# A change to a kernel

A Trainium2 kernel in Tile. Each change is traced through the code before it is run; then its result is given, and at the end why.

## The inputs

From the reference program:

~~~python
D_MODEL = 1024
BATCH = 1
SEQ = 512
DEPTH = 2
N_EVEN = (DEPTH + 1) // 2
N_ODD = DEPTH // 2
EPS = 1e-6
NEG = -1e30
TINY = 1e-30
Q_BLOCK = 128
D_FF = 2816
NUM_BUCKETS = 32
MAX_DISTANCE = 2048
N_BIAS_COLS = 16
MLA_HEADS = 8
MLA_Q_RANK = 256
MLA_KV_RANK = 128
MLA_NOPE = 64
MLA_ROPE = 32
MLA_V = 64
MLA_QK_DIM = MLA_NOPE + MLA_ROPE
ROPE_THETA = 10000.0
DIL_PATTERNS = ((128, 1), (512, 4), (2048, 16))
DIL_HEADS_PER_GROUP = 4
DIL_HEADS = DIL_HEADS_PER_GROUP * len(DIL_PATTERNS)
DIL_HEAD_DIM = 64
DIL_BIAS_COL0 = 0
SWA_HEADS = 8
SWA_KV_HEADS = 2
SWA_HEAD_DIM = 64
SWA_WINDOW = 128
SWA_BIAS_COL0 = 0
NSA_HEADS = 8
NSA_KV_HEADS = 2
NSA_HEAD_DIM = 64
NSA_CMP_LEN = 32
NSA_CMP_STRIDE = 16
NSA_CMP_HIDDEN = 128
NSA_SLC_BLOCK = 64
NSA_TOP_N = 16
NSA_WINDOW = 512
NSA_FORCE = 1e6
NSA_BIAS_COL0 = 8
AB_MLA_COLS = MLA_Q_RANK + MLA_KV_RANK + MLA_ROPE
AB_DIL_COLS = 3 * DIL_HEADS * DIL_HEAD_DIM
AB_IN = AB_MLA_COLS + AB_DIL_COLS
CD_IN = CD_SWA_COLS + CD_NSA_COLS
~~~

The reference program's inputs, by name, type and shape:

~~~text
x: float32 [1, 512, 1024]
rel_bias: float32 [32, 16]
ffn1_norm: float32 [2, 1024]
ffn1_w_gate: float32 [2, 1024, 2816]
ffn1_w_up: float32 [2, 1024, 2816]
ffn1_w_down: float32 [2, 2816, 1024]
mix_norm: float32 [2, 1024]
ffn2_norm: float32 [2, 1024]
ffn2_w_gate: float32 [2, 1024, 2816]
ffn2_w_up: float32 [2, 1024, 2816]
ffn2_w_down: float32 [2, 2816, 1024]
ab_w_in: float32 [1, 1024, 2720]
mla_q_a_norm: float32 [1, 256]
mla_w_q_b: float32 [1, 256, 768]
mla_kv_a_norm: float32 [1, 128]
mla_w_kv_b: float32 [1, 128, 1024]
mla_q_norm: float32 [1, 96]
mla_k_norm: float32 [1, 96]
dil_q_norm: float32 [1, 64]
dil_k_norm: float32 [1, 64]
ab_w_out: float32 [1, 768, 1024]
cd_w_in: float32 [1, 1024, 2072]
swa_q_norm: float32 [1, 64]
swa_k_norm: float32 [1, 64]
swa_sinks: float32 [1, 8]
nsa_q_norm: float32 [1, 64]
nsa_k_norm: float32 [1, 3, 64]
nsa_cmp_pos: float32 [1, 2, 32, 64]
nsa_cmp_w1: float32 [1, 2, 2048, 128]
nsa_cmp_w2: float32 [1, 2, 128, 64]
cd_w_out: float32 [1, 1024, 1024]
~~~

## The kernel

This version passes the check below. Parts that the changes do not touch are left out, as marked.

~~~python
import math
from contextlib import ExitStack
import numpy as np
import concourse.bass as bass
import concourse.tile as tile
from concourse import mybir
F32 = mybir.dt.float32
F32R = mybir.dt.float32r
AF = mybir.ActivationFunctionType
OP = mybir.AluOpType
AX = mybir.AxisListType
T = 512
D = 1024
KT = D // 128
# ... lines 15 to 17 left out
EPS = 1e-6
CONSTS = ("perm", "imask", "cs", "rgain", "lgain", "dgain", "mgain", "sgain", "ngain", "sinks", "cpos", "cw2", "cbig", "cok")
# ... lines 20 to 22 left out
FAMS = {"F0": (256, (0, 4), 1, lambda d: (d >= 0) & (d <= 128)),
        "F1": (128, (4, 8), 4, lambda d: d >= 0),
        "F2": (128, (8, 12), 4, lambda d: (d >= 0) & (d % 4 == 0)),
# ... lines 26 to 33 stand in the diff
        self.tc, self.nc, self.A = tc, tc.nc, A
        self.pu = ctx.enter_context(tc.tile_pool(name="pu", bufs=1))
        self.pw = ctx.enter_context(tc.tile_pool(name="pw", bufs=1))
        self.pc = ctx.enter_context(tc.tile_pool(name="pc", bufs=1))
        self.sm = ctx.enter_context(tc.tile_pool(name="sm", bufs=1))
        self.pd = ctx.enter_context(tc.tile_pool(name="pd", bufs=1, space=bass.MemoryType.DRAM))
        self.pp = ctx.enter_context(tc.tile_pool(name="pp", bufs=1, space=bass.MemoryType.PSUM))
        nc, c = self.nc, self.pc
# ... lines 42 to 47 left out
        self.mhalf = c.tile([128, 1], F32, name="mhalf")
        nc.gpsimd.memset(self.mhalf, -0.5)
    def consts(self):
        nc, c, A = self.nc, self.pc, self.A
# ... lines 52 to 63 left out
    def u(self, tag, name, dt=F32):
        return self.pu.tile([128, 512], dt, name=name, tag=tag, bufs=UNITS[tag])
    def ps(self, tag, name, dt=F32):
        return self.pp.tile([128, 512], dt, name=name, tag=tag, bufs=BANKS[tag])
    def small(self, shape, name, bufs=2):
        return self.sm.tile(shape, F32, name=name, tag=name, bufs=bufs)
    def mid(self, shape, name):
        return self.sm.tile(shape, F32, name=name, tag="mid", bufs=4)
    def load(self, src):
        a, b = src.shape[1:]
        raw = self.pw.tile([128, a * b], F32, name="raw", tag="raw", bufs=3)
        self.nc.sync.dma_start(raw, src.rearrange("p a b -> p (a b)"))
        return raw
    def weight(self, src):
        nc = self.nc
        a, b = src.shape[1:]
        raw = self.load(src)
        hi = self.pw.tile([128, a * b], F32R, name="whi", tag="whi", bufs=2)
        lo = self.pw.tile([128, a * b], F32R, name="wlo", tag="wlo", bufs=2)
# ... lines 83 to 92 left out
    def mm3(self, p, terms):
        for n, (w, x) in enumerate(terms):
            self.nc.tensor.matmul(p, lhsT=w, rhs=x, start=n == 0, stop=n == len(terms) - 1)
    def split(self, src, hi, lo, scale=None):
        nc = self.nc
        if scale is None:
            nc.scalar.copy(hi, src)
            nc.vector.tensor_tensor(lo, src, hi.bitcast(F32), OP.subtract)
        else:
            nc.scalar.activation(hi, src, AF.Copy, scale=scale)
            nc.vector.scalar_tensor_tensor(lo, src, scale, hi.bitcast(F32), OP.mult, OP.subtract)
    def norm_tile(self, j, d):
        nc = self.nc
        x = self.x[d]
        hi, lo = self.u("xm", "xh", F32R), self.u("xm", "xl", F32R)
        self.split(x, hi, lo, self.gn[:, j, d:d + 1])
        self.xg.append((hi, lo))
        if d == 0:
            self.sq = self.u("z", "sqa")
            nc.gpsimd.tensor_tensor(self.sq, x, x, OP.mult)
        else:
            t = self.u("z", "sqt")
            nc.gpsimd.tensor_tensor(t, x, x, OP.mult)
            nc.gpsimd.tensor_tensor(self.sq, self.sq, t, OP.add)
# ... lines 117 to 129 left out
    def norm_bcast(self):
# ... lines 131 to 135 left out
        p = self.ps("t", "prb")
        nc.tensor.matmul(p, lhsT=self.ones, rhs=dg, start=True, stop=True)
        rb = self.u("z", "rb")
        nc.scalar.copy(rb, p)
        return rb
    def ffn(self, li, nj, out=None, setup=False):
        nc = self.nc
# ... lines 143 to 149 stand in the diff
                w = self.weights(gu[f], 4)
                pg, pu = self.ps("s", "pg"), self.ps("t", "pu")
                for p, o in ((pg, 0), (pu, 128)):
                    self.mm3(p, [(w[k][x][:, o:o + 128], xg[k][y]) for k in range(KT) for x, y in TERMS])
                if rb is None:
# ... lines 155 to 161 left out
                ah, al = self.u(atags[n], "ah", F32R), self.u(atags[n + 1], "al", F32R)
                self.split(tu, ah, al)
                a.append((ah, al))
            if setup and not half:
                self.consts()
# ... lines 167 to 173 stand in the diff
                    if nj is not None:
                        self.norm_tile(nj, d)
                    if out is not None:
                        nc.sync.dma_start(out[:, d, :], self.x[d])
    def load_x(self):
        nc = self.nc
        self.x, self.xg = [], []
        for d in range(KT):
# ... lines 182 to 186 left out
    def bias_build(self):
# ... lines 188 to 190 left out
        self.bias = {}
        for name, (c, cols, dist, ok) in FAMS.items():
# ... lines 193 to 197 left out
            for lo in range(0, m, 400):
                hi = min(lo + 400, m)
                w = hi - lo
                oh, mk, v = self.u("z", "oh"), self.u("z", "mk"), self.u("z", "bv")
# ... lines 202 to 206 left out
                nc.sync.dma_start(dr[:, :, lo:hi], v[:n, None, :w].to_broadcast([n, 128, w]))
    def bias_load(self, name, h0, n, dst):
        dr = self.bias[name]
        c = FAMS[name][0]
        m = c + 127
        src = bass.AP(tensor=dr.tensor, offset=dr.offset + h0 * 128 * m + 127,
                      ap=[[m - 1, 128], [128 * m, n], [1, c]])
        self.nc.sync.dma_start(dst.rearrange("p (h c) -> p h c", c=c), src)
# ... lines 215 to 221 stand in the diff
            w = self.weight(src[:, ks[0]:ks[-1] + 1])
            for i in range(4):
                for k in ks:
                    for a, b in TERMS:
                        self.nc.tensor.matmul(ps[i][:, :n], lhsT=sel(self.xg[k][b], i), rhs=w[a][:, k - k0],
# ... lines 227 to 250 stand in the diff
        nc.scalar.activation(s, s, AF.Exp, bias=st, scale=-1.0, accum_out=ss)
    def qk(self, d, q, terms, start, cols):
        for n, (a, b) in enumerate(terms):
            self.nc.tensor.matmul(d, lhsT=a[:, q * 128:(q + 1) * 128], rhs=b[:, cols[0]:cols[1]],
                                  start=start and n == 0, stop=n == len(terms) - 1, skip_group_check=True)
    def full_scores(self, terms, bias):
        st, ss = self.small([128, 4], "st", 4), self.small([128, 4], "ss", 4)
        b0, b1, b2 = (self.ps("s", "s%d" % n) for n in range(3))
# ... lines 259 to 266 stand in the diff
        return e, ss
# ... lines 268 to 304 stand in the diff
        half = lambda x, i: x[i // 2][:, (i % 2) * 256:(i % 2) * 256 + 256]
        e = [half(us, i) for i in range(4)]
        for i in range(4):
            k0 = max(i - 1, 0) * 128
            self.qk(half(banks, i), i, terms, i % 2 == 0, (k0, k0 + 256))
            if i % 2:
                for j in (i - 1, i):
                    d = half(banks, j)
                    if j == 0:
                        self.scores(d[:, 0:128], e[0][:, 128:256], bias[:, 128:256], st[0], ss[0], init)
                    else:
# ... lines 316 to 346 stand in the diff
        res = lambda x, i: x.rearrange("p (s a) -> p a s", a=4)[:, i, :]
        rn, rr = self.norm_scale(), self.norm_scale(res)
        zm = [self.u("z", "zm") for _ in range(4)]
        zr = self.small([128, 4, 32], "zr", 1)
        zqk = [[self.u("z", "zqk") for _ in range(4)] for _ in range(3)]
        zv = [[self.u("z", "zv") for _ in range(2)] for _ in range(3)]
        def put(dst, lo, w, i, p, r=rn):
            nc.scalar.activation(dst, p[:, lo:lo + w], AF.Copy, scale=r[:, i:i + 1])
# ... lines 355 to 367 left out
        def emit_qk(g, half):
            def em(i, p):
                put(zqk[g][i][:, half * 256:half * 256 + 256], 0, 256, i, p, rr)
            return em
        def emit_v(g):
            def em(i, p):
                put(zv[g][i // 2][:, (i % 2) * 256:(i % 2) * 256 + 256], 0, 256, i, p, rr)
            return em
# ... lines 376 to 421 stand in the diff
                nc.tensor.matmul(p[:, :32], lhsT=self.perm[:, 0, a], rhs=spm[:, a].rearrange("p i n -> p (i n)"),
                                 start=a == 0, stop=a == 3)
            nc.vector.tensor_copy(al[:, :, :, 1:3, :].rearrange("p i t g e -> p i t (g e)"),
                                  p[:, :32].rearrange("p (i t n) -> p i t n", i=4, t=2))
            mm = self.small([128, 4, 2], "mm")
            nc.vector.tensor_reduce(mm, al[:, :, 0].rearrange("p i g e -> p i e g"), AX.X, OP.min)
            dd = self.small([128, 4, 3, 2], "dd")
            nc.vector.tensor_tensor(dd, mm[:, :, None, :].to_broadcast([128, 4, 3, 2]), al[:, :, 0], OP.subtract)
# ... lines 430 to 434 left out
            nc.vector.tensor_tensor(dd, dd, mm[:, :, None, :].to_broadcast([128, 4, 3, 2]), OP.mult)
            p = self.ps("t", "pst")
            for a in range(4):
                nc.tensor.matmul(p[:, a * 16:a * 16 + 16], lhsT=self.perm[:, 1, a],
                                 rhs=dd[:, :, 1:3, :].rearrange("p i g e -> p i (g e)"),
                                 start=a == 0, stop=a == 3, skip_group_check=True)
            wm = self.mid([128, 4, 4, 4], "wm")
            nc.vector.tensor_tensor(wm, p[:, :64].rearrange("p (a i n) -> p a i n", a=4, i=4),
# ... lines 443 to 489 stand in the diff
        nat = lambda x, i: x[:, i * 128:(i + 1) * 128]
        ss = self.small([128, 3, 4], "lss", 1)
        for i in range(4):
            for n, v in enumerate((zm[i][:, 0:256], zm[i][:, 256:384], zr[:, i])):
                t = self.u("t", "sq")
                nc.vector.scalar_tensor_tensor(t[:, :v.shape[1]], v, 1.0, v, OP.mult, OP.mult,
                                               accum_out=ss[:, n, i:i + 1])
# ... lines 497 to 499 left out
        ssr = self.small([128, 4], "lssr", 1)
# ... lines 501 to 512 left out
        for n in range(2):
            for s in range(2):
                nc.vector.tensor_tensor(tab[:, n, s], self.cs[:, s],
                                        self.rgain[:, n, s, None, :].to_broadcast([128, 4, 32]), OP.mult)
        kr = self.small([128, 4, 32], "kr", 1)
        kt = self.mid([128, 4, 32], "krt")
        nc.vector.tensor_tensor(kr, zr, tab[:, 1, 0], OP.mult)
        nc.vector.tensor_tensor(kt[:, :, 0:16], zr[:, :, 16:32], tab[:, 1, 1, :, 0:16], OP.mult)
        nc.vector.tensor_tensor(kt[:, :, 16:32], zr[:, :, 0:16], tab[:, 1, 1, :, 16:32], OP.mult)
        nc.vector.tensor_tensor(kr, kr, kt, OP.add)
# ... lines 523 to 567 stand in the diff
                    h = 2 * pr + e
# ... lines 569 to 585 stand in the diff
        r = self.norm_scale()
        nat = lambda x, i: x[:, i * 128:(i + 1) * 128]
        two = lambda x, i: x[i // 2][:, (i % 2) * 256:(i % 2) * 256 + 256]
        zc = [self.u("z", "zc") for _ in range(4)]
        znq = [self.u("z", "znq") for _ in range(4)]
        znk = [self.u("z", "znk") for _ in range(2)]
        znv = [self.u("z", "znv") for _ in range(2)]
# ... lines 593 to 611 left out
        nc.scalar.activation(gate, gate, AF.Exp, scale=-1.0)
        nc.vector.tensor_scalar(gate, gate, 1.0, None, OP.add)
        nc.vector.reciprocal(gate, gate)
        gates = gate.rearrange("p i (h b) -> p i h b", b=3)
        kch, kcl, vbd = self.compress(zc)
# ... lines 617 to 623 stand in the diff
        for t in range(2):
            fu = [self.u("z", "fu") for _ in range(2)]
            fv = [f[:, :496].rearrange("p (m g c) -> p m g c", m=8, g=2) for f in fu]
            for g in range(2):
                p = self.ps("t", "pct")
# ... lines 629 to 631 left out
                for l in range(2):
                    es = slice(64 * l, 64 * l + 64)
# ... lines 634 to 660 left out
        jk, ss = self.mid([64, 64], "kcj"), self.small([64, 1], "kcs", 1)
        nc.vector.tensor_copy(kc[:, 0], p[:64, :64])
        nc.vector.scalar_tensor_tensor(jk, kc[:, 0], 1.0, kc[:, 0], OP.mult, OP.mult, accum_out=ss)
        nc.vector.tensor_scalar(ss, ss, 1.0 / 64, EPS, OP.mult, OP.add)
        nc.gpsimd.tensor_tensor(ss, ss, self.mhalf[:64], OP.pow)
        nc.vector.tensor_scalar(kc[:, 1], kc[:, 0], ss, None, OP.mult)
        nc.vector.tensor_copy(kc[:, 0], kc[:, 1])
        p = self.ps("t", "pkt")
        nc.tensor.transpose(p[:, :64], kc.rearrange("p a e -> p (a e)"), self.ident[:64, :64])
# ... lines 670 to 678 stand in the diff
            nc.vector.tensor_copy(y, gl[1][:, g, None, :].to_broadcast([128, 4, 32]))
            p = self.ps("t", "pvc")
            nc.tensor.matmul(p[:, :64], lhsT=y.rearrange("p a c -> p (a c)"), rhs=self.cw2[:, 1], start=True,
                             stop=True)
# ... lines 683 to 696 stand in the diff
    def stack_t(self, st, h):
        p = self.ps("t", "pqt", F32R)
        self.transposes(p, [((128, i * 128), st[i][:, h * 128:(h + 1) * 128]) for i in range(4)])
        q = self.u("qk", "qst", F32R)
        self.nc.scalar.copy(q, p.bitcast(F32))
        return q
# ... lines 703 to 737 stand in the diff
                for h in range(4):
                    o = i * 128 + h * 32
                    for n, k in enumerate((kch, kcl)):
                        nc.tensor.matmul(p[:, o:o + 32], lhsT=qs[h][:, i * 128:(i + 1) * 128],
                                         rhs=k[:, g * 32:g * 32 + 32], start=i == 0 and h == 0 and n == 0,
                                         stop=n == 1, skip_group_check=True)
            e = self.u("e", "ec")
            ev = e.rearrange("p (i h c) -> p i h c", i=4, h=4)
            pv = p.rearrange("p (i h c) -> p i h c", i=4, h=4)
# ... lines 747 to 751 left out
            nc.vector.tensor_tensor(ev, ev, m[:, :, :, None].to_broadcast([128, 4, 4, 32]), OP.subtract)
            nc.scalar.activation(e, e, AF.Exp, scale=-1.0)
            for i in range(4):
                nc.vector.tensor_tensor(ev[:, i], ev[:, i], self.cok[:, i, None, :].to_broadcast([128, 4, 32]),
                                        OP.mult)
            nc.vector.tensor_reduce(m, ev, AX.X, OP.add)
            nc.vector.tensor_scalar(m, m, 1e-30, None, OP.max)
# ... lines 759 to 768 stand in the diff
                    self.bias_load("F4", 4 * g + h, 1, nb)
                    for b in range(2):
                        ex, sm = self.full_scores([(qs[h], ks[b][0]), (qs[h], ks[b][1])], nb)
# ... lines 772 to 797 stand in the diff
                self.bias_load("F3", 4 * g + 2 * j, 2, nb)
                for f in range(2):
                    h = 4 * g + 2 * j + f
                    q = self.stack_t(st, 2 * j + f)
                    s = self.small([128, 3, 4], "ws", 4)
                    col = lambda n: [s[:, n, i:i + 1] for i in range(4)]
                    ex = self.band_scores([(q, k[0]), (q, k[1])], nb[:, f * 256:f * 256 + 256], col(0), col(1),
                                          self.sinks[:, 1, h:h + 1])
                    nc.scalar.activation(s[:, 2], s[:, 0], AF.Exp, bias=self.sinks[:, 0, h:h + 1], scale=1.0)
                    nc.vector.tensor_tensor(s[:, 1], s[:, 1], s[:, 2], OP.add)
# ... lines 808 to 818 stand in the diff
    u = up.reshape(KT, 128, NF, 128).transpose(2, 1, 0, 3)
    d = down.reshape(2, HF, 128, KT, 128).transpose(0, 3, 2, 1, 4)
    return np.concatenate([g, u], -1), d
def pack(i):
    A = {}
    A["xT"] = i["x"][0].T.reshape(KT, 128, T).transpose(1, 0, 2)
# ... lines 825 to 836 left out
    oh, mk = [], []
    for c, _, dist, ok in FAMS.values():
# ... lines 839 to 865 left out
    A["qb"] = i["mla_w_q_b"][0].reshape(2, 128, 2, 384).transpose(2, 1, 0, 3)
    kv = i["mla_w_kv_b"][0].reshape(128, 2, 4, 2, 64).transpose(1, 0, 3, 2, 4)
    A["kvb"] = kv.reshape(2, 128, 1, 512)
    A["lgain"] = np.concatenate([i["mla_q_a_norm"][0], i["mla_kv_a_norm"][0]]).reshape(3, 128).T
    qg, kg = i["mla_q_norm"][0], i["mla_k_norm"][0]
    one = np.ones(32, f32)
    A["mgain"] = np.stack([np.concatenate([qg[:64], one]), np.concatenate([kg[:64], one])], 1)
# ... lines 873 to 879 stand in the diff
    for n, t in enumerate(([kc, vc], [nq[:, :256]], [nq[:, 256:]], [ks, kw], [vs, vw, ng], [sq[:, :256]],
                           [sq[:, 256:]], [sk, sv])):
        t = np.concatenate(t, 1)
        A["cd%d" % n] = t.reshape(KT, 128, t.shape[1]).transpose(1, 0, 2)
# ... lines 884 to 886 left out
    A["cpos"] = i["nsa_cmp_pos"][0].reshape(2, 16, 128).transpose(2, 0, 1)
    A["cw1"] = i["nsa_cmp_w1"][0].reshape(2, 16, 128, 128).transpose(0, 2, 1, 3)
    A["cw2"] = i["nsa_cmp_w2"][0].transpose(1, 0, 2)
    tok = np.arange(4)[None, :, None] * 128 + p[:, None, None]
    c = np.arange(32)[None, None, :]
# ... lines 892 to 898 stand in the diff
        t = Trunk(ctx, tc, A)
# ... lines 900 to 911 left out
    A = {k[3:]: nc.dram_tensor(k, v.shape, mybir.dt.from_np(v.dtype), kind="ExternalInput").ap()
         for k, v in arrays.items()}
# ... lines 914 to 919 left out
~~~

## The check

Each version is built for the chip and then run in the instruction-level simulator with its race detector on. The run must end, and the outputs must be finite and agree with the reference within bounds. A version can fail by a data race, a semaphore race, a deadlock, NaN or inf, wrong values, a read of memory that it has not written, or a refusal by the build. The simulator fills memory that was never written with NaN and refuses most reads of bytes that still belong to an earlier tile. Tile gives a tile its slot at its first write; tiles of one tag take their slots in the order in which the code first writes them, while other ready work may be reordered; a deadlock over slots is found when the kernel is built. The race detector takes semaphore waits and drains, with what follows from them, as order. Queue order serves between TensorE's matmuls and transposes, except in the row-tile case below; on another engine it does not order a compute instruction's write after an earlier compute instruction's read, whatever the distance. It also counts as data races, when nothing orders them, two engines on one PSUM bank and 32-partition quadrant, reads included; two matmuls from different row tiles of one tiling mode into one bank and quadrant; and two Pool instructions in which different Q7 cores both read or both write the same 16 partitions, the cores being counted from each operand's start partition. A wait on an engine's compute instruction covers its earlier compute instructions. Most reads of SBUF or PSUM bytes last written under another tensor's name are refused, padding included.

## Change 1, to the kernel above

~~~diff
--- before.py
+++ after.py
@@ -26,8 +26,8 @@
         "F3": (256, (0, 8), 1, lambda d: (d >= 0) & (d < 128)),
         "F4": (512, (8, 16), 1, lambda d: d >= 0)}
 FOFF = dict(zip(FAMS, np.cumsum([0] + [f[0] + 127 for f in FAMS.values()]).tolist()))
-UNITS = {"x": 8, "xm": 16, "z": 26, "o": 8, "qk": 8, "e": 8, "t": 8}
-BANKS = {"s": 3, "t": 3, "o": 2}
+UNITS = {"x": 8, "xm": 16, "z": 26, "o": 8, "qk": 6, "e": 9, "t": 6}
+BANKS = {"s": 3, "t": 2, "o": 1, "z": 2}
 TERMS = ((0, 0), (1, 0), (0, 1))
 class Trunk:
     def __init__(self, ctx, tc, A):
@@ -143,7 +143,7 @@
         gu, dn = self.A["gu"][li], self.A["dn"][li]
         xg, rb = self.xg, None
         self.xg = []
-        atags = ["o"] * 8 + ["qk"] * 8 + ["e"] * 6
+        atags = ["o"] * 8 + ["e"] * 9 + ["qk"] * 5
         for half in range(2):
             a = []
             for f in range(half * HF, (half + 1) * HF):
@@ -167,7 +167,7 @@
                 self.bias_build()
             for d in range(KT):
                 w = self.weights(dn[half, d], 6)
-                p = self.ps("o", "py")
+                p = self.ps("z", "py")
                 self.mm3(p, [(w[f][i], a[f][j]) for f in range(HF) for i, j in TERMS])
                 nc.vector.scalar_tensor_tensor(self.x[d], p, 0.5, self.x[d], OP.mult, OP.add)
                 if half:
@@ -215,7 +215,7 @@
     def proj(self, src, sel, emit):
         n = src.shape[2]
         self.turn = not getattr(self, "turn", False)
-        ps = [self.ps(t, "pz") for t in ("ttto" if self.turn else "ssso")]
+        ps = [self.ps(t, "pz") for t in ("zztt" if self.turn else "ssso")]
         per = 1024 // n
         for k0 in range(0, KT, per):
             ks = range(k0, min(k0 + per, KT))
@@ -227,24 +227,41 @@
                                               start=k == 0 and a == b, stop=k == KT - 1 and b == 1)
                 if ks[-1] == KT - 1:
                     emit(i, ps[i][:, :n])
-    def head_norm(self, z, dst=None):
-        nc = self.nc
-        h, w = z.shape[1:]
-        t = self.u("t", "sq")
-        tv = t[:, :h * w].rearrange("p (a b) -> p a b", a=h)
-        nc.scalar.activation(tv, z, AF.Square)
-        r = self.small([128, 8], "hr", 4)[:, :h]
-        nc.vector.tensor_reduce(r, tv, AX.X, OP.add)
+    def head_norm(self, zs, dst=None):
+        nc = self.nc
+        h, w = zs[0].shape[1:]
+        r = self.small([128, 4, 8], "hr", 3)[:, :, :h]
+        for i, z in enumerate(zs):
+            t = self.u("t", "sq")
+            tv = t[:, :h * w].rearrange("p (a b) -> p a b", a=h)
+            if i % 2:
+                nc.scalar.activation(tv, z, AF.Square)
+            else:
+                nc.gpsimd.tensor_tensor(tv, z, z, OP.mult)
+            nc.vector.tensor_reduce(r[:, i], tv, AX.X, OP.add)
         self.rsq(r, r, w)
-        if dst is None:
-            nc.vector.tensor_tensor(z, z, r[:, :, None].to_broadcast([128, h, w]), OP.mult)
-        else:
-            nc.vector.tensor_tensor(dst, z[:, :, None, :].to_broadcast([128, h, 2, w]),
-                                    r[:, :, None, None].to_broadcast([128, h, 2, w]), OP.mult)
+        for i, z in enumerate(zs):
+            if dst is None:
+                nc.vector.tensor_tensor(z, z, r[:, i, :, None].to_broadcast([128, h, w]), OP.mult)
+            else:
+                nc.vector.tensor_tensor(dst[i], z[:, :, None, :].to_broadcast([128, h, 2, w]),
+                                        r[:, i, :, None, None].to_broadcast([128, h, 2, w]), OP.mult)
     def transposes(self, p, blocks):
         for o, s in blocks:
             self.nc.tensor.transpose(p[:o[0], o[1]:o[1] + 128], s,
                                      self.identr if s.dtype == F32R else self.ident)
+    def copy(self, dst, src, scale=None):
+        nc = self.nc
+        self.flip = not getattr(self, "flip", False)
+        if self.flip:
+            if scale is None:
+                nc.scalar.copy(dst, src)
+            else:
+                nc.scalar.activation(dst, src, AF.Copy, scale=scale)
+        elif scale is None:
+            nc.vector.tensor_copy(dst, src)
+        else:
+            nc.vector.tensor_scalar(dst, src, scale, None, OP.mult)
     def scores(self, sp, s, nbias, st, ss, init=3e38):
         nc = self.nc
         nc.vector.tensor_tensor_reduce(s, sp, nbias, 1.0, init, OP.add, OP.min, st)
@@ -259,8 +276,10 @@
         dst = [b0[:, 0:256], b0[:, 256:512], b1[:, :384], b2]
         u0, u1, u2 = (self.u("e", "e%d" % n) for n in range(3))
         e = [u0[:, 0:128], u0[:, 256:512], u1[:, :384], u2]
+        least = 256 if terms[0][0].dtype == F32R else 0
         for i in (3, 2, 0, 1):
-            self.qk(dst[i], i, terms, i != 1, (0, max(256, 128 * (i + 1))))
+            w = max(least, 128 * (i + 1))
+            self.qk(dst[i][:, :w], i, terms, i != 1, (0, w))
             for j in ((), (0, 1), (2,), (3,))[i]:
                 w = 128 * (j + 1)
                 self.scores(dst[j][:, :w], e[j], bias[:, 512 - w:], st[:, j:j + 1], ss[:, j:j + 1])
@@ -268,37 +287,33 @@
     def scale_rows(self, e, w):
         self.nc.gpsimd.tensor_scalar(e, e, w, 1.0, OP.mult, OP.mult)
     def pt(self, blocks):
-        nc = self.nc
         p = self.ps("t", "pt")
-        self.transposes(p, [((128, o), v) for o, v in blocks])
-        lo, hi = blocks[0][0], blocks[-1][0] + 128
-        h, l = self.u("t", "th", F32R), self.u("t", "tl", F32R)
-        if lo:
-            nc.gpsimd.memset(h[:, :lo].bitcast(F32), 0.0)
-            nc.gpsimd.memset(l[:, :lo].bitcast(F32), 0.0)
-        self.split(p[:, lo:hi], h[:, lo:hi], l[:, lo:hi])
-        return h, l
-    def pv(self, o, terms, first, last):
-        terms = [(v[x], t[y][:, f:g], q) for v, t, (f, g), q in terms for x, y in TERMS]
-        for n, (v, m, q) in enumerate(terms):
-            self.nc.tensor.matmul(o[:, q:q + m.shape[1]], lhsT=v, rhs=m, start=first and n == 0,
-                                  stop=last and n == len(terms) - 1, skip_group_check=True)
+        self.transposes(p, [((128, n * 128), v) for n, v in enumerate(blocks)])
+        t = self.u("t", "th")
+        n = len(blocks) * 128
+        self.copy(t[:, :n], p[:, :n])
+        return t
+    def pv(self, o, v, t, start, stop):
+        self.nc.tensor.matmul(o, lhsT=v, rhs=t, start=start, stop=stop, skip_group_check=True)
     def full_pv(self, o, v, e, rs, first, last):
         for i in range(4):
             self.scale_rows(e[i], rs[:, i:i + 1])
         blk = lambda j, i: e[i][:, j * 128:(j + 1) * 128]
-        a = self.pt([(128 * i, blk(0, i)) for i in range(4)])
-        self.pv(o, [(v[0], a, (0, 512), 0)], first, False)
-        b = self.pt([(128 * i - 128, blk(1, i)) for i in range(1, 4)])
-        self.pv(o, [(v[1], b, (0, 384), 128)], False, False)
-        c = self.pt([(128, blk(3, 3)), (256, blk(2, 2)), (384, blk(2, 3))])
-        self.pv(o, [(v[2], c, (256, 512), 256), (v[3], c, (0, 256), 256)], False, last)
-    def band_pv(self, o, v, e, first, last):
+        a = self.pt([blk(0, i) for i in range(4)])
+        self.pv(o, v[0], a, first, False)
+        b = self.pt([blk(1, i) for i in range(1, 4)])
+        self.pv(o[:, 128:], v[1], b[:, 0:384], False, False)
+        c = self.pt([blk(2, 2), blk(2, 3), blk(3, 3)])
+        self.pv(o[:, 256:], v[2], c[:, 0:256], False, False)
+        self.pv(o[:, 384:], v[3], c[:, 256:384], False, last)
+    def band_pv(self, o, v, e, last):
         blk = lambda j, i: e[i][:, 128:256] if i == j else e[i][:, 0:128]
-        a = self.pt([(0, blk(0, 0)), (128, blk(0, 1)), (256, blk(1, 1)), (384, blk(1, 2))])
-        self.pv(o, [(v[0], a, (0, 256), 0), (v[1], a, (256, 512), 128)], first, False)
-        b = self.pt([(128, blk(3, 3)), (256, blk(2, 2)), (384, blk(2, 3))])
-        self.pv(o, [(v[2], b, (256, 512), 256), (v[3], b, (0, 256), 256)], False, last)
+        a = self.pt([blk(0, 0), blk(0, 1), blk(1, 1), blk(1, 2)])
+        self.pv(o[:, 0:256], v[0], a[:, 0:256], True, False)
+        self.pv(o[:, 128:384], v[1], a[:, 256:512], False, False)
+        b = self.pt([blk(2, 2), blk(2, 3), blk(3, 3)])
+        self.pv(o[:, 256:512], v[2], b[:, 0:256], False, False)
+        self.pv(o[:, 384:512], v[3], b[:, 256:384], False, last)
     def band_scores(self, terms, bias, st, ss, init=3e38):
         banks = [self.ps("s", "s0"), self.ps("s", "s1")]
         us = [self.u("e", "e0"), self.u("e", "e1")]
@@ -316,31 +331,35 @@
                         self.scores(d, e[j], bias, st[j], ss[j], init)
         return e
     def tile_scores(self, terms, bias, st, ss):
-        banks = [self.ps("s", "s0"), self.ps("s", "s1")]
-        u = self.u("e", "e0")
+        nc = self.nc
+        p, u = self.ps("s", "s0"), self.u("e", "e0")
         e = [u[:, i * 128:(i + 1) * 128] for i in range(4)]
         for i in range(4):
-            k0 = min(i, 2) * 128
-            self.qk(banks[i // 2][:, (i % 2) * 256:(i % 2) * 256 + 256], i, terms, i % 2 == 0, (k0, k0 + 256))
-            if i % 2:
-                for j in (i - 1, i):
-                    f = (j % 2) * 256 + (128 if j == 3 else 0)
-                    self.scores(banks[j // 2][:, f:f + 128], e[j], bias, st[j], ss[j])
+            self.qk(p[:, i * 128:(i + 1) * 128], i, terms, i == 0, (i * 128, (i + 1) * 128))
+        for i in range(4):
+            nc.vector.tensor_tensor_reduce(e[i], p[:, i * 128:(i + 1) * 128], bias, 1.0, 3e38, OP.add, OP.min,
+                                           st[:, i:i + 1])
+        mx = self.small([128, 4], "mx")
+        nc.vector.tensor_scalar(mx, st, -1.0, None, OP.mult)
+        uv = u.rearrange("p (i k) -> p i k", i=4)
+        nc.gpsimd.tensor_tensor(uv, uv, mx[:, :, None].to_broadcast([128, 4, 128]), OP.add)
+        nc.scalar.activation(u, u, AF.Exp, scale=-1.0)
+        nc.vector.tensor_reduce(ss, uv, AX.X, OP.add)
         return e
-    def out_proj(self, src, feats, nj):
+    def out_proj(self, src, feats, nj, tag="o"):
         self.xg = []
         nf = len(feats)
-        fs = []
-        for f in feats:
-            h, l = self.u("qk", "oh", F32R), self.u("e", "ol", F32R)
-            self.split(f, h, l)
-            fs.append((h, l))
         for d in range(KT):
             w = self.weights(src[d], nf)
-            p = self.ps("o", "py")
-            self.mm3(p, [(w[f][a], fs[f][b]) for f in range(nf) for a, b in TERMS])
+            p = self.ps("z", "py")
+            self.mm3(p, [(w[f][a], feats[f][b]) for f in range(nf) for a, b in TERMS])
             self.nc.vector.tensor_tensor(self.x[d], p, self.x[d], OP.add)
-            self.norm_tile(nj, d)
+            if nj is not None:
+                self.norm_tile(nj, d)
+    def feature(self, o, tag):
+        h, l = self.u(tag, "oh", F32R), self.u(tag, "ol", F32R)
+        self.split(o, h, l)
+        return h, l
     def mix0(self, nj):
         nc, A = self.nc, self.A
         nat = lambda x, i: x[:, i * 128:(i + 1) * 128]
@@ -376,46 +395,43 @@
         for g in (1, 2):
             for n, em in enumerate((emit_qk(g, 0), emit_qk(g, 1), emit_v(g))):
                 self.proj(A["abp%d" % (3 * g - 3 + n)], res, em)
-        fd = self.dilated(zqk, zv)
-        fm = self.latent(zm, zr)
-        self.out_proj(A["abo"], fm + fd, nj)
+        f = self.dilated(zqk, zv) + self.latent(zm, zr)
+        self.out_proj(A["abo0"], f[:4], None)
+        self.out_proj(A["abo1"], f[4:], nj)
     def dilated(self, zqk, zv):
         nc = self.nc
         feats = []
+        mk = self.imask
         for g in range(3):
-            for i in range(4):
-                self.head_norm(zqk[g][i].rearrange("p (h e) -> p h e", h=8))
-        mk = self.imask
+            self.head_norm([z.rearrange("p (h e) -> p h e", h=8) for z in zqk[g]])
         for pr in range(2):
             b0, b1 = self.u("z", "b0"), self.u("z", "b1")
             self.bias_load("F0", 2 * pr, 2, b0)
             self.bias_load("F1", 2 * pr, 2, b1[:, 0:256])
             self.bias_load("F2", 2 * pr, 2, b1[:, 256:512])
             al = self.small([128, 4, 2, 3, 2], "al")
-            sp = self.small([128, 4, 8], "sp")
+            sp = self.small([128, 8, 4], "sp")
             ex = {}
             for g in range(3):
                 pq, pk = self.ps("t", "pqt"), self.ps("t", "pkt")
                 self.transposes(pq, [((128, i * 128), zqk[g][i][:, pr * 128:pr * 128 + 128]) for i in range(4)])
                 self.transposes(pk, [((128, i * 128), zqk[g][i][:, 256 + pr * 128:384 + pr * 128])
                                      for i in range(4)])
-                qh, ql, kh, kl = (self.u("qk", n, F32R) for n in ("qth", "qtl", "kth", "ktl"))
-                self.split(pq, qh, ql)
-                self.split(pk, kh, kl, self.dgain[:, 0:1])
+                q, k = self.u("qk", "qt"), self.u("qk", "kt")
+                self.copy(q, pq)
+                self.copy(k, pk, self.dgain[:, 0:1])
                 for e in range(2):
                     es = slice(64 * e, 64 * e + 64)
-                    terms = [(qh[es], kh[es]), (qh[es], kl[es]), (ql[es], kh[es])]
                     if g == 0:
-                        ex[g, e] = self.band_scores(terms, b0[:, e * 256:e * 256 + 256],
+                        ex[g, e] = self.band_scores([(q[es], k[es])], b0[:, e * 256:e * 256 + 256],
                                                     [al[:, i, 0, 0, e:e + 1] for i in range(4)],
                                                     [al[:, i, 1, 0, e:e + 1] for i in range(4)])
                     else:
                         n = 2 * (g - 1) + e
-                        ex[g, e] = self.tile_scores(terms, b1[:, n * 128:n * 128 + 128],
-                                                    [sp[:, i, n:n + 1] for i in range(4)],
-                                                    [sp[:, i, 4 + n:5 + n] for i in range(4)])
+                        ex[g, e] = self.tile_scores([(q[es], k[es])], b1[:, n * 128:n * 128 + 128], sp[:, n],
+                                                    sp[:, 4 + n])
             spm = self.mid([128, 4, 4, 8], "spm")
-            nc.vector.tensor_tensor(spm, sp[:, :, None, :].to_broadcast([128, 4, 4, 8]),
+            nc.vector.tensor_tensor(spm, sp.rearrange("p n a -> p a n")[:, :, None, :].to_broadcast([128, 4, 4, 8]),
                                     mk[:, None, :, None].to_broadcast([128, 4, 4, 8]), OP.mult)
             p = self.ps("t", "pst")
             for a in range(4):
@@ -443,47 +459,23 @@
                                     mk[:, None, :, None].to_broadcast([128, 4, 4, 4]), OP.mult)
             wp = self.small([128, 4, 4], "wp")
             nc.vector.tensor_reduce(wp, wm.rearrange("p a i n -> p a n i"), AX.X, OP.add)
-            v0 = []
-            for n in range(2):
-                hl = [self.u("xm", "pv", F32R) for _ in range(2)]
-                dst = []
-                for v in hl:
-                    w = v[:, :384].rearrange("p (a b e) -> p a b e", a=2, b=3)
-                    nc.gpsimd.memset(w[:, :, 1].bitcast(F32), 0.0)
-                    dst.append(w[:, :, 0:3:2])
-                self.split(zv[0][n].rearrange("p (a h e) -> p a h e", a=2, e=64)[:, :, 2 * pr:2 * pr + 2], *dst)
-                v0 += [[v[:, ii * 192:ii * 192 + 192] for v in hl] for ii in range(2)]
             o = self.ps("o", "po")
+            val = lambda g, i, e: zv[g][i // 2][:, (i % 2) * 256 + pr * 128 + e * 64:
+                                               (i % 2) * 256 + pr * 128 + e * 64 + 64]
             for e in range(2):
+                oe = o[64 * e:64 * e + 64]
                 for i in range(4):
                     x = ex[0, e][i]
                     self.scale_rows(x[:, 128:256] if i == 0 else x, dd[:, i, 0, e:e + 1])
-                self.band_pv(o, [[x[:, 64 * e:64 * e + 128] for x in v] for v in v0], ex[0, e], e == 0, e == 1)
-            oc = self.u("o", "oc")
-            nc.scalar.copy(oc, o)
-            ob = [self.ps("s", "po1"), self.ps("s", "po2")]
-            for g in (1, 2):
-                vh, vl = self.u("xm", "dvh", F32R), self.u("xm", "dvl", F32R)
-                for n in range(2):
-                    self.split(zv[g][n].rearrange("p (a c) -> p a c", a=2)[:, :, pr * 128:pr * 128 + 128],
-                               *(v[:, n * 256:n * 256 + 256].rearrange("p (a c) -> p a c", a=2) for v in (vh, vl)))
-                for e in range(2):
+                self.band_pv(oe, [val(0, i, e) for i in range(4)], ex[0, e], False)
+                for g in (1, 2):
                     for i in range(4):
                         self.scale_rows(ex[g, e][i], wp[:, i, (g - 1) * 2 + e:(g - 1) * 2 + e + 1])
-                for b in range(2):
-                    t = self.pt([((2 * ii + e) * 128, ex[g, e][2 * b + ii]) for ii in range(2) for e in range(2)])
-                    for ii in range(2):
-                        i = 2 * b + ii
-                        self.pv(ob[b], [([v[:, i * 128:(i + 1) * 128] for v in (vh, vl)], t,
-                                         (ii * 256, ii * 256 + 256), ii * 256)], g == 1 and ii == 0, g == 2)
-            ocv = oc.rearrange("p (s a) -> p a s", a=4)
-            for b in range(2):
-                for e in range(2):
-                    es = slice(64 * e, 64 * e + 64)
-                    nc.vector.tensor_tensor(ocv[es, 2 * b:2 * b + 2],
-                                            ob[b][es].rearrange("p (a e s) -> p a e s", a=2, e=2)[:, :, e],
-                                            ocv[es, 2 * b:2 * b + 2], OP.add)
-            feats.append(oc)
+                    t = self.pt(ex[g, e])
+                    for i in range(4):
+                        self.pv(oe.rearrange("p (s a) -> p a s", a=4)[:, i], val(g, i, e),
+                                t[:, i * 128:(i + 1) * 128], False, g == 2 and i == 3)
+            feats.append(self.feature(o, "o"))
         return feats
     def latent(self, zm, zr):
         nc, A = self.nc, self.A
@@ -523,45 +515,44 @@
         cmask = self.u("z", "cmask")
         nc.sync.dma_start(cmask, A["cmask"])
         feats = []
+        heads = lambda x, w: x[:, :4 * w].rearrange("p (h e) -> p h e", h=4)
         for half in range(2):
             wq, wkv = self.weight(A["qb"][half]), self.weight(A["kvb"][half])
-            qn, kn, vv = [], [], []
+            qn, kn, vv = [], [], [self.u("xm", "vv") for _ in range(2)]
+            s8, r8 = self.small([128, 4, 8], "ms"), self.small([128, 4, 8], "mr")
             for i in range(4):
-                pq, pk = self.ps("o", "pq"), self.ps("o", "pk")
+                pq, pk = self.ps("z", "pq"), self.ps("z", "pk")
                 self.mm3(pq[:, :384], [(nat(lat[k][b], i), wq[a][:, k]) for k in range(2) for a, b in TERMS])
                 self.mm3(pk, [(nat(lat[2][b], i), wkv[a][:, 0]) for a, b in TERMS])
-                heads = lambda x, w: x[:, :4 * w].rearrange("p (h e) -> p h e", h=4)
                 q, k = self.u("xm", "qn"), self.u("xm", "kn")
-                s8, r8 = self.small([128, 8], "ms"), self.small([128, 8], "mr")
-                nc.scalar.activation(q[:, :384], pq[:, :384], AF.Square)
-                nc.vector.tensor_reduce(s8[:, :4], heads(q, 96), AX.X, OP.add)
-                nc.scalar.activation(k[:, :256], pk[:, :256], AF.Square)
-                nc.vector.tensor_reduce(s8[:, 4:], heads(k, 64), AX.X, OP.add)
-                nc.vector.tensor_scalar(r8[:, :4], s8[:, :4], 1.0 / 96, EPS, OP.mult, OP.add)
-                nc.vector.tensor_scalar(r8[:, 4:], s8[:, 4:], ssr[:, i:i + 1], 1.0 / 96, OP.add, OP.mult)
-                nc.gpsimd.tensor_tensor(r8, r8, self.mhalf.to_broadcast([128, 8]), OP.pow)
                 qv, kv = heads(q, 96), heads(k, 96)
-                nc.vector.tensor_tensor(qv, heads(pq, 96), r8[:, :4, None].to_broadcast([128, 4, 96]), OP.mult)
-                nc.vector.tensor_tensor(kv[:, :, :64], heads(pk, 64), r8[:, 4:, None].to_broadcast([128, 4, 64]),
+                nc.scalar.copy(q[:, :384], pq[:, :384])
+                nc.scalar.copy(kv[:, :, :64], heads(pk, 64))
+                nc.vector.tensor_copy(vv[i // 2][:, (i % 2) * 256:(i % 2) * 256 + 256], pk[:, 256:])
+                t = self.u("t", "sq")
+                nc.gpsimd.tensor_tensor(heads(t, 96), qv, qv, OP.mult)
+                nc.vector.tensor_reduce(s8[:, i, :4], heads(t, 96), AX.X, OP.add)
+                t = self.u("t", "sq")
+                nc.gpsimd.tensor_tensor(heads(t, 64), kv[:, :, :64], kv[:, :, :64], OP.mult)
+                nc.vector.tensor_reduce(s8[:, i, 4:], heads(t, 64), AX.X, OP.add)
+                nc.vector.tensor_scalar(r8[:, i, 4:], s8[:, i, 4:], ssr[:, i:i + 1], 1.0 / 96, OP.add, OP.mult)
+                qn.append(qv)
+                kn.append(kv)
+            nc.vector.tensor_scalar(r8[:, :, :4], s8[:, :, :4], 1.0 / 96, EPS, OP.mult, OP.add)
+            nc.gpsimd.tensor_tensor(r8, r8, self.mhalf[:, :, None].to_broadcast([128, 4, 8]), OP.pow)
+            for i in range(4):
+                qv, kv = qn[i], kn[i]
+                nc.vector.tensor_tensor(qv, qv, r8[:, i, :4, None].to_broadcast([128, 4, 96]), OP.mult)
+                nc.vector.tensor_tensor(kv[:, :, :64], kv[:, :, :64], r8[:, i, 4:, None].to_broadcast([128, 4, 64]),
                                         OP.mult)
                 nc.gpsimd.tensor_tensor(kv[:, :, 64:], kr[:, i, None, :].to_broadcast([128, 4, 32]),
-                                        r8[:, 4:, None].to_broadcast([128, 4, 32]), OP.mult)
+                                        r8[:, i, 4:, None].to_broadcast([128, 4, 32]), OP.mult)
                 t = self.mid([128, 4, 32], "rp")
                 bc = lambda s, a, b: tab[:, 0, s, i, None, a:b].to_broadcast([128, 4, b - a])
                 nc.gpsimd.tensor_tensor(t[:, :, 0:16], qv[:, :, 80:96], bc(1, 0, 16), OP.mult)
                 nc.gpsimd.tensor_tensor(t[:, :, 16:32], qv[:, :, 64:80], bc(1, 16, 32), OP.mult)
                 nc.gpsimd.tensor_tensor(qv[:, :, 64:], qv[:, :, 64:], bc(0, 0, 32), OP.mult)
                 nc.gpsimd.tensor_tensor(qv[:, :, 64:], qv[:, :, 64:], t, OP.add)
-                hl = [self.u("xm", n, F32R) for n in ("vh", "vl")]
-                dst = []
-                for v in hl:
-                    w = v[:, :384].rearrange("p (a b e) -> p a b e", a=2, b=3)
-                    nc.gpsimd.memset(w[:, :, 1].bitcast(F32), 0.0)
-                    dst.append(w[:, :, 0:3:2])
-                self.split(pk[:, 256:].rearrange("p (a b e) -> p a b e", a=2, b=2), *dst)
-                qn.append(qv)
-                kn.append(kv)
-                vv.append(hl)
             for pr in range(2):
                 o = self.ps("o", "po")
                 for e in range(2):
@@ -569,17 +560,16 @@
                     pq, pk = self.ps("t", "pqt"), self.ps("t", "pkt")
                     self.transposes(pq, [((96, i * 128), qn[i][:, h]) for i in range(4)])
                     self.transposes(pk, [((96, i * 128), kn[i][:, h]) for i in range(4)])
-                    qh, ql, kh, kl = (self.u("qk", n, F32R)[:96] for n in ("qth", "qtl", "kth", "ktl"))
-                    self.split(pq[:96], qh, ql, self.mgain[:, 0:1])
-                    self.split(pk[:96], kh, kl)
-                    ex, sm = self.full_scores([(qh, kh), (qh, kl), (ql, kh)], cmask)
+                    q, k = self.u("qk", "qt")[:96], self.u("qk", "kt")[:96]
+                    self.copy(q, pq[:96], self.mgain[:, 0:1])
+                    self.copy(k, pk[:96])
+                    ex, sm = self.full_scores([(q, k)], cmask)
                     rs = self.small([128, 4], "rs")
                     nc.vector.reciprocal(rs, sm)
-                    b = pr * 192 + e * 64
-                    self.full_pv(o, [[x[:, b:b + 128] for x in v] for v in vv], ex, rs, e == 0, e == 1)
-                oc = self.u("o", "oc")
-                nc.scalar.copy(oc, o)
-                feats.append(oc)
+                    self.full_pv(o[64 * e:64 * e + 64],
+                                 [vv[i // 2][:, (i % 2) * 256 + h * 64:(i % 2) * 256 + h * 64 + 64] for i in range(4)],
+                                 ex, rs, True, True)
+                feats.append(self.feature(o, "o" if half == 0 else "z"))
         return feats
     def mix1(self, nj):
         nc, A = self.nc, self.A
@@ -617,7 +607,8 @@
         fn = self.selected(znq, [two(znk, i) for i in range(4)], [two(znv, i) for i in range(4)], gates, kch, kcl,
                            vbd)
         fs = self.window(zsq, [two(zskv, i) for i in range(4)])
-        self.out_proj(A["cdo"], fs + fn, nj)
+        self.out_proj(A["cdo0"], fn, None)
+        self.out_proj(A["cdo1"], fs, nj)
     def compress(self, zc):
         nc, A = self.nc, self.A
         gl = []
@@ -670,9 +661,8 @@
         kch = self.sm.tile([128, 64], F32R, name="kch", tag="kch", bufs=1)
         kcl = self.sm.tile([128, 64], F32R, name="kcl", tag="kcl", bufs=1)
         self.split(p[:, :64], kch, kcl, self.ngain[:, 1:2])
-        vh, vl = self.u("z", "vbh", F32R), self.u("z", "vbl", F32R)
-        nc.gpsimd.memset(vh.bitcast(F32), 0.0)
-        nc.gpsimd.memset(vl.bitcast(F32), 0.0)
+        vb = self.u("z", "vb")
+        nc.gpsimd.memset(vb, 0.0)
         vbd = {}
         for g in range(2):
             y = self.mid([128, 4, 32], "gr")
@@ -683,14 +673,14 @@
             for h in range(4):
                 rs = slice(32 * h, 32 * h + 32)
                 o = (2 * g + h // 2) * 128 + (h % 2) * 64
-                self.split(p[rs, :64], vh[rs, o:o + 64], vl[rs, o:o + 64])
+                nc.vector.tensor_copy(vb[rs, o:o + 64], p[rs, :64])
             for j in range(2):
                 o = (2 * g + j) * 128
-                vbd[g, j] = [v[:, o:o + 128] for v in (vh, vl)]
+                vbd[g, j] = vb[:, o:o + 128]
         return kch, kcl, vbd
     def stack(self, z, h0, n):
         nc = self.nc
-        s = self.u("z", "qst", F32R)
+        s = self.u("xm", "qst", F32R)
         v = s[:, :n * 128].rearrange("p (h a e) -> p h a e", h=n, a=2)
         self.split(z[:, h0 * 64:(h0 + n) * 64].rearrange("p (h e) -> p h e", h=n), v[:, :, 0], v[:, :, 1])
         return s
@@ -703,35 +693,20 @@
     def key_t(self, kd, n, gain):
         p = self.ps("t", "pkt")
         self.transposes(p, [((128, i * 128), kd[i][:, n * 128:(n + 1) * 128]) for i in range(4)])
-        h, l = self.u("qk", "kth", F32R), self.u("qk", "ktl", F32R)
+        h, l = self.u("z", "kth", F32R), self.u("z", "ktl", F32R)
         self.split(p, h, l, gain)
         return h, l
-    def val_pad(self, zs, o, tag):
-        nc = self.nc
-        r = []
-        for n in range(2):
-            hl = [self.u(tag, "vp", F32R) for _ in range(2)]
-            for ii in range(2):
-                dst = []
-                for v in hl:
-                    w = v[:, ii * 192:ii * 192 + 192].rearrange("p (b e) -> p b e", b=3)
-                    nc.gpsimd.memset(w[:, 0:3:2].bitcast(F32), 0.0)
-                    dst.append(w[:, 1])
-                self.split(zs[2 * n + ii][:, o:o + 64], *dst)
-                r.append([v[:, ii * 192:ii * 192 + 192] for v in hl])
-        return r
     def selected(self, zq, zk, zv, gates, kch, kcl, vbd):
         nc = self.nc
-        kd, feats = [], []
-        for i in range(4):
-            self.head_norm(zq[i].rearrange("p (h e) -> p h e", h=8))
-            t = self.u("z", "kd")
-            self.head_norm(zk[i].rearrange("p (h e) -> p h e", h=4), t.rearrange("p (h a e) -> p h a e", h=4, a=2))
-            kd.append(t)
+        feats = []
+        self.head_norm([z.rearrange("p (h e) -> p h e", h=8) for z in zq])
+        kd = [self.u("z", "kd") for _ in range(4)]
+        self.head_norm([z.rearrange("p (h e) -> p h e", h=4) for z in zk],
+                       [t.rearrange("p (h a e) -> p h a e", h=4, a=2) for t in kd])
         for g in range(2):
             st = [self.stack(zq[i], 4 * g, 4) for i in range(4)]
             ks = [self.key_t(kd, 2 * b + g, self.ngain[:, 2 + b:3 + b]) for b in range(2)]
-            vs = [self.val_pad(zv, b * 128 + g * 64, "xm") for b in range(2)]
+            vs = [[z[:, b * 128 + g * 64:b * 128 + g * 64 + 64] for z in zv] for b in range(2)]
             qs = [self.stack_t(st, h) for h in range(4)]
             p = self.ps("s", "pc")
             for i in range(4):
@@ -759,10 +734,10 @@
             nc.vector.reciprocal(m, m)
             nc.vector.tensor_tensor(m, m, gates[:, :, 4 * g:4 * g + 4, 0], OP.mult)
             nc.vector.tensor_tensor(ev, ev, m[:, :, :, None].to_broadcast([128, 4, 4, 32]), OP.mult)
-            pc = self.pt([(i * 128, e[:, i * 128:(i + 1) * 128]) for i in range(4)])
+            pc = self.pt([e[:, i * 128:(i + 1) * 128] for i in range(4)])
             for j in range(2):
                 o = self.ps("o", "po")
-                self.pv(o, [(vbd[g, j], pc, (0, 512), 0)], True, False)
+                self.pv(o, vbd[g, j], pc, True, False)
                 for f in range(2):
                     h = 2 * j + f
                     nb = self.u("z", "b4")
@@ -772,26 +747,20 @@
                         rs = self.small([128, 4], "rs")
                         nc.vector.reciprocal(rs, sm)
                         nc.vector.tensor_tensor(rs, rs, gates[:, :, 4 * g + h, 1 + b], OP.mult)
-                        c = 64 - 64 * f
-                        self.full_pv(o, [[x[:, c:c + 128] for x in v] for v in vs[b]], ex, rs, False,
-                                     f == 1 and b == 1)
-                oc = self.u("o", "oc")
-                nc.scalar.copy(oc, o)
-                feats.append(oc)
+                        self.full_pv(o[64 * f:64 * f + 64], vs[b], ex, rs, False, b == 1)
+                feats.append(self.feature(o, "o"))
         return feats
     def window(self, zq, zkv):
         nc = self.nc
-        kd, feats = [], []
-        for i in range(4):
-            self.head_norm(zq[i].rearrange("p (h e) -> p h e", h=8))
-            t = self.u("z", "kd")
-            self.head_norm(zkv[i][:, 0:128].rearrange("p (h e) -> p h e", h=2),
-                           t[:, :256].rearrange("p (h a e) -> p h a e", h=2, a=2))
-            kd.append(t)
+        feats = []
+        self.head_norm([z.rearrange("p (h e) -> p h e", h=8) for z in zq])
+        kd = [self.u("z", "kd") for _ in range(4)]
+        self.head_norm([z[:, 0:128].rearrange("p (h e) -> p h e", h=2) for z in zkv],
+                       [t[:, :256].rearrange("p (h a e) -> p h a e", h=2, a=2) for t in kd])
         for g in range(2):
             st = [self.stack(zq[i], 4 * g, 4) for i in range(4)]
             k = self.key_t(kd, g, self.sgain[:, 1:2])
-            v = self.val_pad(zkv, 128 + g * 64, "xm")
+            v = [z[:, 128 + g * 64:192 + g * 64] for z in zkv]
             for j in range(2):
                 o = self.ps("o", "po")
                 nb = self.u("z", "b3")
@@ -808,11 +777,8 @@
                     nc.vector.reciprocal(s[:, 1], s[:, 1])
                     for i in range(4):
                         self.scale_rows(ex[i][:, 128:256] if i == 0 else ex[i], s[:, 1, i:i + 1])
-                    c = 64 - 64 * f
-                    self.band_pv(o, [[x[:, c:c + 128] for x in vt] for vt in v], ex, f == 0, f == 1)
-                oc = self.u("o", "oc")
-                nc.scalar.copy(oc, o)
-                feats.append(oc)
+                    self.band_pv(o[64 * f:64 * f + 64], v, ex, True)
+                feats.append(self.feature(o, "z"))
         return feats
 def pack_ffn(gate, up, down):
     g = gate.reshape(KT, 128, NF, 128).transpose(2, 1, 0, 3)
@@ -873,7 +839,8 @@
     rg = np.stack([np.stack([v[64:], np.concatenate([v[80:], v[64:80]])]) for v in (qg, kg)])
     A["rgain"] = np.broadcast_to(rg, (128, 2, 2, 32))
     A["dgain"] = np.stack([np.tile(i["dil_q_norm"][0], 2), np.tile(i["dil_k_norm"][0], 2)], 1)
-    A["abo"] = i["ab_w_out"][0].reshape(6, 128, KT, 128).transpose(2, 1, 0, 3)
+    wo = i["ab_w_out"][0].reshape(6, 128, KT, 128).transpose(2, 1, 0, 3)
+    A["abo"] = [wo[:, :, [4, 5, 0, 1]], wo[:, :, 2:4]]
     w = i["cd_w_in"][0]
     o = np.cumsum([0, 512, 128, 128, 512] + [128] * 6 + [24])
     sq, sk, sv, nq, kc, vc, ks, vs, kw, vw, ng = (w[:, o[n]:o[n + 1]] for n in range(11))
@@ -892,7 +859,10 @@
     ok = (c < 31) & (c * 16 + 31 <= tok)
     A["cok"] = ok.astype(f32)
     A["cbig"] = np.where(ok, 0.0, BIG).astype(f32)
-    A["cdo"] = i["cd_w_out"][0].reshape(8, 128, KT, 128).transpose(2, 1, 0, 3)
+    wo = i["cd_w_out"][0].reshape(8, 128, KT, 128).transpose(2, 1, 0, 3)
+    A["cdo"] = [wo[:, :, 4:], wo[:, :, :4]]
+    for n in ("abo", "cdo"):
+        A[n + "0"], A[n + "1"] = A.pop(n)
     return {k: np.ascontiguousarray(v) for k, v in A.items()}
 def build(tc, A, out):
     with ExitStack() as ctx:
~~~

### Trace

1. Hunks in order.
 - `UNITS`: qk 8→6, e 8→9, t 8→6. `BANKS`: t 2, o 1, new z 2.
 - `ffn`: `atags` reordered; `py` on "z". `proj`: tags "zztt"/"ssso".
 - `head_norm` takes a list; new `copy`.
 - `full_scores`: narrower widths. `pt`/`pv`/`full_pv`/`band_pv`: one F32 tile, outputs on 64-partition halves.
 - `tile_scores`: one bank, batched exp. `out_proj` is split in two; `feature` makes hi/lo.
 - `dilated`, `latent`, `compress`, `selected`, `window`: F32 values without padding, new tags.
 - `pack`: `abo`/`cdo` cut in two.

2. Banks: 3+2+1+2 = 8, the whole of PSUM. `proj` takes z,z,t,t or s,s,s,o, each within its count. `dilated` holds `pqt`, `pkt` on t (2 of 2); both leave by `self.copy` before `pt` needs one. `full_scores` takes 3 of s; in `selected` the `pc` bank's printed accesses precede it. The single "o" bank: the next `po` is first written after `feature(o, ...)` has read the last one. No printed cycle.

3. FFN tags: 8+9+5 = 22 entries. The two halves of w_down use HF = 2816/128/2 = 11 pairs, so 22 tiles. n=16 takes ("e","qk"). Half 1 waits for half 0's down matmuls, issued earlier. Closed.

4. Does a `dilated` pass fit "e"? Group 0: two heads × 2 tiles = 4; groups 1, 2: 1 tile per head, 4 more. 8 live of 9. "qk" uses 2 per group. `selected` has 4 `qst` in qk of 6, since `key_t` moved to z. Closed.

5. Tag "o" in SBUF, mix0: dilated features 2×2, latent half 0 2×2, in all 8 of 8; half 1 goes to z. Mix1: `selected` gives 4 features, 8 tiles; `window` puts 8 in z. z during `selected`: znq 4, znk 2, znv 2, zsq 4, zskv 2, vb 1, kd 4, ks 4, b4 1 = 24 of 26. In `window`: zsq 4, zskv 2, kd 4, key 2, b3 1, features 8 = 21. xm in latent: 2+4+4 = 10 of 16. The tiles `lat` are made in left-out lines. In the old code six of them live into half 1 could sit neither in o, qk, e nor xm, whose counts were full, so z or t remains; in t the new 6 would leave none for `sq`. The printed lines do not decide this.

6. `full_scores`, F32: `least` = 0. Order 3,2,0,1: i=3 writes b2 512 wide, i=2 b1 384, i=0 b0[0:128] with start, i=1 b0[256:512] without. The PSUM page says that a first matmul clears the written bits of the whole bank in its quadrants, so i=1 finds clear bits and overwrites. Reads are `e[j]` widths 128, 256, 384, 512, all written. F32R callers keep 256. Closed.

7. Do the half outputs break accumulation? `band_pv(oe, ...)` starts with o[64e:64e+64, 0:256]; M=64 covers two quadrants, so e=1 leaves e=0's bits alone. Then 128:384 adds on 128:256 and overwrites 256:384; 256:512 adds then overwrites; 384:512 adds. All 512 columns are written before the strided pieces `(s a) -> p a s`, i=0..3, which add at columns 4s+i. `selected` starts with `vbd` over 128 partitions and adds halves afterwards. `latent` starts each half with `True`. All have K=128, one row tile, so different column tiles are no conflict; TensorE completes in order. Both operands are F32, and the start partitions 0 and 64 are legal column positions. Closed.

8. Row tiles: `q[es]`, K=64, at rows 0 and 64. Each head's scores use their own "s" tile, and a bank returns only after VectorE has read it. Inside `tile_scores` all four matmuls share one row tile. Closed.

9. `tile_scores` values: i=0 uses columns 0:128, i=3 384:512, each q block against its own k block. `st` gets the minimum of s; `mx` = -min; `uv` = s - min; exp(-(s-min)), summed along X into `ss`. The same as `bias=st, scale=-1.0`. Pool touches only SBUF. `sp` is now [128,8,4], written at [:, n] and [:, 4+n], and read through `"p n a -> p a n"`: consistent.

10. `pt` packs blocks from 0. `full_pv`: a covers i=0..3; b 0:384 lands at o[:,128:]; c holds (2,2),(2,3),(3,3), the first 256 to o[:,256:] and the last 128 to o[:,384:]. `band_pv` matches likewise. Only `t[:, :n]` is read. `val(g,i,e)` at (i%2)*256+pr*128+e*64 matches the old slices.

11. `latent`: `pq`, `pk` are copied to SBUF, so Pool squares SBUF. `r8[:, i, 4:]` is written in the first loop, `r8[:, :, :4]` after it, then pow over [128,4,8] with `self.mhalf[:, :, None]`. `kv[:, :, 64:]` is written before `transposes` reads it. `vv` columns (i%2)*256+h*64 lie in what the vector copy wrote. ScalarE and VectorE reading one `pk` bank are ordered by the same-bank tracking. Closed.

12. `head_norm`: r[:, i] gets [128,h] for i=0..3, all four written; the last use broadcasts `r[:, i, :, None, None]`. `self.rsq(r, r, w)` now receives [128,4,h] where it had [128,h]. Its body is left out; whether its broadcast of `mhalf` takes three dimensions cannot be read here.

13. `copy` may send the gain to VectorE as a [P,1] scalar, for `mgain` on 96 partitions with dst `[:96]`: shapes agree. PSUM is a single tensor input. Legal.

14. Weights: mix0 features are dilated 0,1 then latent 0..3; rows were latent 0..3, dilated 4,5. `[4,5,0,1]` then `2:4` matches f[:4], f[4:]. Mix1: `4:` with `fn`, `:4` with `fs`, matching the old `fs + fn`. The first `out_proj` adds to x without a norm; the second adds and norms. `A.pop` leaves the four arrays the calls name. Closed.

15. Space: units fall from 82 to 79, and the small tiles grow by less. Banks are exactly 8.

16. Every printed access closes. The riskiest new one is accumulation on partition halves, closed by the start on each half's own quadrants in `band_pv`, or by the full-width `vbd` start. Remaining doubt lies in `rsq` and the tags in left-out lines. The forecast is a pass.

Verdict before the run: it passes the check (chance of passing: 72 in 100).

### Result

The version passed the check.

## Why change 1 passed

A near version deadlocked:

~~~text
DeadlockException: Deadlock detected!
Tile whi_13383 (needed by I-13385, InstTensorCopy from kernel.py::83) is waiting for a slot of tag 'whi' (without tag= or offset=, a tile's tag is its name) of pool 'pw' (bufs=2); all of that tag's slots are held by whi_13343, whi_13363.
Tile raw_13441 (needed by I-13442, InstDMACopy from kernel.py::75) is waiting for a slot of tag 'raw' (without tag= or offset=, a tile's tag is its name) of pool 'pw' (bufs=3); all of that tag's slots are held by raw_13381, raw_13401, raw_13421.
[cut]
~~~

From that version to this one:

~~~diff
--- before.py
+++ after.py
@@ -694,5 +694,5 @@
         p = self.ps("t", "pkt")
         self.transposes(p, [((128, i * 128), kd[i][:, n * 128:(n + 1) * 128]) for i in range(4)])
-        h, l = self.u("qk", "kth", F32R), self.u("qk", "ktl", F32R)
+        h, l = self.u("z", "kth", F32R), self.u("z", "ktl", F32R)
         self.split(p, h, l, gain)
         return h, l
~~~

The change cuts tag `"qk"` from 8 slots to 6, and `selected` is where that could most easily have broken. For each `g` it makes `ks` by two calls of `key_t`, each writing a `kth` and a `ktl`, four tiles. It then makes `qs = [self.stack_t(st, h) for h in range(4)]`, four `qst` tiles in `"qk"`. All eight stay live: the `pc` matmuls read all four `qs`, and the `full_scores` calls read `ks` and `qs` later.

With 8 slots the earlier kernel held exactly eight. With 6 and the keys still in `"qk"`, the third `qst` would need a seventh slot, while the slots held are freed only by work that needs all four `qs`. The line that prevents this is `h, l = self.u("z", "kth", F32R), self.u("z", "ktl", F32R)`. It leaves four `qst` in `"qk"`, and the trace's printed total for `"z"` is 24 of 26.

The near version differs only in that line and deadlocked in the build. Its printed message names `whi` and `raw`, not `"qk"`: likely the weight loads queued behind the stalled TensorE work, with the `"qk"` entry in the cut part. The deciding rule, that a tile waits for a free slot of its tag, comes from the message; the counts come from the code.

On a chip. No chip run of this version is shown, and a pass in the simulator leaves that open.

The trace in hindsight. The forecast was right. Step 4 decided it: "`selected` has 4 `qst` in qk of 6, since `key_t` moved to z", together with the z total of 24 of 26 in step 5.

Step 5 is false in "o, qk, e nor xm, whose counts were full". Only xm was full in the old `latent`, at 16. The old o held 6 of 8 in all, qk 4 per head, and e 3 per `full_scores` call. Six more in one tag would still overflow each, so the inference stands if all six share a tag.

Steps 2, 5 and 12 rested on left-out lines: the reads of `pc`, the tag of `lat`, and the body of `rsq`. The pass settles that none of these fails the check.

To carry over. When a change cuts the slots of a Tile tag, count the tiles of that tag that are live together in each function, including those that helpers such as `key_t` and `stack_t` write before the first work that can free one.
